# A change to a kernel

A Trainium2 kernel in raw Bass. Each change is traced through the code before it is run; then its result is given, and at the end why.

## The inputs

From the reference program:

~~~python
D_MODEL = 1024
BATCH = 1
SEQ = 512
DEPTH = 2
DEC_BATCH = 8
DEC_SEQ = 8
PAST_LEN = 256
PAGE_SIZE = 128
N_HEADS_A = 8
HEAD_DIM_A = 64
WIDTH_A = N_HEADS_A * HEAD_DIM_A
Q_BLOCK = 128
WIDTH_B = 512
N_BLOCKS_B = 8
BLOCK_B = WIDTH_B // N_BLOCKS_B
CONV_B = 4
LRU_C = 8.0
WIDTH_C = 512
CONV_C = 3
N_BRANCH = 3
FFN_HIDDEN = 2816
RMS_EPS = 1e-6
IN_SIZES = (WIDTH_A, WIDTH_A, WIDTH_A, N_HEADS_A, WIDTH_B, WIDTH_B, WIDTH_C, WIDTH_C, WIDTH_C, N_BRANCH * D_MODEL)
N_IN = 3 * WIDTH_A + N_HEADS_A + 2 * WIDTH_B + 3 * WIDTH_C + N_BRANCH * D_MODEL
N_MIX = WIDTH_A + WIDTH_B + WIDTH_C
kernel_name = 'fox_rglru_shortconv_macaron_step'
~~~

The reference program's inputs, by name, type and shape:

~~~text
x_prompt: float32 [1, 512, 1024]
x_sample: float32 [8, 8, 1024]
cache_k: float32 [20, 2, 128, 8, 64]
cache_v: float32 [20, 2, 128, 8, 64]
cache_logf: float32 [20, 2, 128, 8]
state_lru_h: float32 [8, 2, 512]
state_lru_conv: float32 [8, 2, 3, 512]
state_sc_conv: float32 [8, 2, 2, 512]
page_table: int32 [8, 2]
ffn1_norm: float32 [2, 1024]
ffn1_w_in: float32 [2, 1024, 5632]
ffn1_w_out: float32 [2, 2816, 1024]
mix_norm: float32 [2, 1024]
w_in: float32 [2, 1024, 7176]
b_forget: float32 [2, 8]
q_norm: float32 [2, 64]
k_norm: float32 [2, 64]
lru_conv_w: float32 [2, 4, 512]
lru_conv_b: float32 [2, 512]
lru_wa: float32 [2, 8, 64, 64]
lru_ba: float32 [2, 512]
lru_wx: float32 [2, 8, 64, 64]
lru_bx: float32 [2, 512]
lru_lambda: float32 [2, 512]
sc_conv_w: float32 [2, 3, 512]
w_branch: float32 [2, 1536, 1024]
w_out: float32 [2, 1024, 1024]
ffn2_norm: float32 [2, 1024]
ffn2_w_in: float32 [2, 1024, 5632]
ffn2_w_out: float32 [2, 2816, 1024]
~~~

## The kernel

This version passes the check below. Parts that the changes do not touch are left out, as marked.

~~~python
from contextlib import ExitStack
import concourse.bass as bass
import numpy as np
from concourse import mybir
F32 = mybir.dt.float32
F32R = mybir.dt.float32r
BF16 = mybir.dt.bfloat16
I32 = mybir.dt.int32
ALU = mybir.AluOpType
ACT = mybir.ActivationFunctionType
AX = mybir.AxisListType
P = 128
D = 1024
KD = D // P
DEPTH = 2
SEQ = 512
QB = SEQ // P
SB, ST = 8, 8
NS = SB * ST
N = SEQ + NS
HF = N // 2
H, HD = 8, 64
PAIRS = H // 2
WID = 512
FFN = 2816
EPS = 1e-6
PAGE = 128
NPG = 2
PAST = NPG * PAGE
N_IN = 3 * WID + H + 2 * WID + 3 * WID + 3 * D
COL_Q, COL_K, COL_V, COL_F = 0, WID, 2 * WID, 3 * WID
COL_BX = COL_F + H
COL_BY, COL_SB, COL_SC, COL_SX, COL_G = (COL_BX + WID * n for n in range(1, 6))
CONV_B, CONV_C = 4, 3
HB_, HC_ = CONV_B - 1, CONV_C - 1
STEP_B, STEP_C = HB_ + ST, HC_ + ST
UB, UC = HB_ + SEQ + SB * STEP_B, HC_ + SEQ + SB * STEP_C
XB, XCW = UB - HB_, UC - HC_
SB0, SC0 = HB_ + SEQ, HC_ + SEQ
R_CW, R_CB, R_BA, R_BX, R_LAM, R_SW, R_H0, R_CS, R_SS, NR = 0, 4, 5, 6, 7, 8, 11, 19, 43, 59
O_HP, O_CP, O_SP, O_HS, O_CS, O_SS, NO = 0, 1, 4, 6, 14, 38, 54
C_ID, C_ONE, C_BONE, C_IND, C_MREP, C_REP, C_SEL, C_M12 = 0, 128, 256, 384, 896, 960, 1088, 1104
C_KEEP = 1106
C_MD, C_MS = C_KEEP, C_KEEP + P
NCONST = C_KEEP + 2 * P
NEG = -1e30
F_W = 2 * H
X_LOADS, IN_LOADS = 3, 21
class Stage:
    def __init__(self, plan, steps, units, tiles):
        assert steps == 1 or (units % 2 == 0 and tiles % 4 == 0)
        self.steps, self.units, self.tiles = steps, units, tiles
        self.first_unit, self.first_tile = plan["units"], plan["tiles"]
        plan["units"] += steps * units
        plan["tiles"] += steps * tiles
        self.plan = plan
    def slot(self, k):
        return (self.first_tile + k) % 4
    def turn(self, k, layer, step=0):
        whole = self.plan["layer_tiles"] // 4
        return layer * whole + step * (self.tiles // 4) + (self.plan["before"] + self.first_tile + k) // 4
    def unit(self, k, layer, step=0):
        return layer * self.plan["layer_units"] + step * self.units + self.first_unit + k
    def unit_slot(self, k):
        return (self.first_unit + k) % 2
AHEAD = 3
PRE_TILES = 12
def make_plan():
    plan = {"units": 0, "tiles": 0, "before": PRE_TILES, "layer_tiles": 0, "layer_units": 0}
    s = {}
    def ffn(name):
        s[name + "norm"] = Stage(plan, 1, 0, 1)
        s[name] = []
        for pairs in (4, 4, 3):
            s[name].append((Stage(plan, pairs, 2, 4), Stage(plan, 2, 2, 4), 2 * pairs))
    ffn("ffn1")
    s["mixnorm"] = Stage(plan, 1, 0, 1)
    s["fv"] = Stage(plan, 1, 2, 8)
    s["pair"] = Stage(plan, PAIRS, 4, 24)
    s["state"] = Stage(plan, 1, 0, 1)
    s["merge"] = Stage(plan, 4, 6, 12)
    s["out"] = Stage(plan, 2, 2, 4)
    ffn("ffn2")
    plan["tiles_used"] = plan["tiles"]
    plan["tiles"] += -plan["tiles"] % 4
    plan["layer_tiles"], plan["layer_units"] = plan["tiles"], plan["units"]
    assert plan["units"] % 2 == 0
    return s, plan
def sequences(buf, first, step, at, n):
    return buf[:, first:first + SB * step].rearrange("p (s c) -> p s c", c=step)[:, :, at:at + n]
def one_each(buf, at):
    return buf[:, SB0:SB0 + SB * STEP_B].rearrange("p (s c) -> p s c", c=STEP_B)[:, :, at]
def build(nc, t_in, t_out):
    S, plan = make_plan()
    with ExitStack() as ctx:
        ctx.enter_context(nc.allow_non_contiguous_dma(reason="one value per partition: forget biases"))
        def sem(name):
            return ctx.enter_context(nc.semaphore(name))
        def sb(name, shape, dt=F32, where=ctx):
            return where.enter_context(nc.sbuf_tensor(name, shape, dt))
        ps = [ctx.enter_context(nc.psum_tensor(f"ps{i}", [P, 2, 512], F32)) for i in range(4)]
        x = sb("x", [P, KD, N])
        hh = sb("hh", [P, KD, N], F32R)
        hl = sb("hl", [P, KD, N], F32R)
        wraw = sb("wraw", [P, 2, KD * 256])
        whi = sb("whi", [P, 2, KD * P], F32R)
        wlo = sb("wlo", [P, 2, KD * P], F32R)
        const = sb("const", [P, C_KEEP])
        identb = sb("identb", [P, P], BF16)
        maskd = sb("maskd", [P, P], BF16)
        masks = sb("masks", [P, P], BF16)
        par_all = sb("par_all", [P, DEPTH, 4 * NR])
        gains = sb("gains", [P, DEPTH + 1, 26])
# ... lines 114 to 123 left out
        wfl = sb("wfl", [P, KD * F_W + P - F_W], F32R)
# ... lines 125 to 131 left out
            ah = sb("ah", [P, 8, N], F32R, m)
            al = sb("al", [P, 8, N], F32R, m)
# ... lines 134 to 176 left out
            ml = sb("ml", [P, KD, N], F32R, m)
        x_loaded = sem("x_loaded")
        in_loaded, pages_loaded = sem("in_loaded"), sem("pages_loaded")
        unit_loaded = [sem(f"unit_loaded{i}") for i in range(2)]
        hi_ready, lo_ready = sem("hi_ready"), sem("lo_ready")
        filled = [sem(f"filled{i}") for i in range(4)]
        freed = [sem(f"freed{i}") for i in range(4)]
# ... lines 184 to 189 left out
        wf_loaded, wf_hi, wf_ready = sem("wf_loaded"), sem("wf_hi"), sem("wf_ready")
# ... lines 191 to 203 left out
        def wait_apart(eng, what, value):
            if not isinstance(value, int):
                value = eng.snap(value)
                eng.compute_val(value)
            eng.wait_ge(pre_done, 1)
            eng.wait_ge(what, value)
        def cols(k):
            return ps[k][:, :, 0:HF]
        def chunk(buf, at):
            return buf[:, bass.ds(at, 1), :].rearrange("p a n -> p (a n)")
        def norm_gain(L, at):
            return gains[:, bass.ds(L, 1), bass.ds(at, 1)].rearrange("p l n -> p (l n)")
        def two(ap):
            return ap.rearrange("p (b n) -> p b n", b=2)
        def raw_tile(u, j, rowwise=False):
            if rowwise:
                return wraw[:, u, j * 4 * P:(j + 1) * 4 * P].rearrange("p (k c) -> p k c", c=P)
            return wraw[:, u, :].rearrange("p (k c) -> p k c", c=256)[:, :, j * P:(j + 1) * P]
        def split_tile(buf, j, rowwise=False):
            n = 4 if rowwise else KD
            return buf[:, j, 0:n * P].rearrange("p (k c) -> p k c", c=P)
        def ahead(st, k):
            k2 = k + 2
            rowwise = st is S["pair"] and k2 in (6, 7)
            return k2 // 2, k2 % 2, rowwise
        block = ctx.enter_context(nc.Block())
        @block.sync
        def _(sp):
            sp.dma_start(const[:, :], t_in["const_table"][:, 0:C_KEEP]).then_inc(x_loaded, 16)
            sp.dma_start(xin[:, 0:4, :], t_in["x_prompt"].rearrange("a (b p) d -> p (a b) d", p=P)).then_inc(x_loaded, 16)
            sp.dma_start(xin[0:NS, 4, :], t_in["x_sample"].rearrange("s t d -> (s t) d")).then_inc(x_loaded, 16)
            for n, name in enumerate(("ffn1_norm", "mix_norm", "ffn2_norm")):
                sp.dma_start(rowsg[8 * n:8 * n + 8, :, :], t_in[name].rearrange("l (k p) -> k l p", p=P)).then_inc(in_loaded, 16)
            for n, name in enumerate(("q_norm", "k_norm")):
                for e in range(2):
# ... lines 239 to 241 left out
            for name, r in (("lru_conv_b", R_CB), ("lru_ba", R_BA), ("lru_bx", R_BX), ("lru_lambda", R_LAM)):
                sp.dma_start(rows[r:r + 1, :, :], t_in[name].rearrange("(a l) n -> a l n", a=1)).then_inc(in_loaded, 16)
            sp.dma_start(rows[R_H0:R_H0 + SB, :, :], t_in["state_lru_h"]).then_inc(in_loaded, 16)
            for name, r, n in (("state_lru_conv", R_CS, HB_), ("state_sc_conv", R_SS, HC_)):
                for l in range(DEPTH):
                    sp.dma_start(rows[r:r + n * SB, l, :], t_in[name][:, l, :, :]).then_inc(in_loaded, 16)
            for e in range(2):
                sp.dma_start(bfor[H * e:H * (e + 1), :], t_in["b_forget"].rearrange("l h -> h l")).then_inc(in_loaded, 16)
            sp.dma_start(cmask[:, :], t_in["const_table"][:, C_KEEP:NCONST]).then_inc(in_loaded, 16)
            sp.dma_start(pages[:], t_in["page_table"].rearrange("s g -> (s g)").rearrange("(a n) -> a n", a=1)).then_inc(pages_loaded, 16)
            def load(st, k, L, i, *parts):
                n = st.unit(k, L, i)
                u = st.unit_slot(k)
                sp.wait_ge(lo_ready, n * 2 - 2 + AHEAD)
                at = 0
                for name, k0, kc, c0, nc_ in parts:
                    src = t_in[name].rearrange("l (k p) n -> l p k n", p=P)[bass.ds(L, 1), :, k0:k0 + kc, bass.ds(c0, nc_)]
                    width = sum(q[4] for q in parts)
                    dst = wraw[:, u, 0:KD * width].rearrange("p (k c) -> p k c", c=width)[:, 0:kc, at:at + nc_]
                    sp.dma_start(dst, src.rearrange("l p k n -> p (l k) n")).then_inc(unit_loaded[u], 32 // len(parts))
                    at += nc_
            def ffn(name, L):
                w1, w2 = name + "_w_in", name + "_w_out"
                done = 0
                for st_in, st_out, kc in S[name]:
                    with sp.Fori(0, st_in.steps) as i:
                        load(st_in, 0, L, i, (w1, 0, KD, i * 256 + done * P, 256))
                        load(st_in, 1, L, i, (w1, 0, KD, i * 256 + (done * P + FFN), 256))
                    with sp.Fori(0, 2) as i:
                        for k in range(2):
                            load(st_out, k, L, i, (w2, done, kc, i * 512 + 256 * k, 256))
                    if name == "ffn1" and done == 0:
                        past_forgets(L)
                    done += kc
            def past_forgets(L):
                norm = S["ffn1norm"]
                wait_apart(sp, filled[norm.slot(0)], norm.turn(0, L) + 1)
                sp.wait_ge(pages_loaded, 16)
                for s in range(SB):
                    for g in range(NPG):
                        page = sp.value_load(pages[0:1, s * NPG + g:s * NPG + g + 1], min_val=0, max_val=t_in["cache_k"].shape[0] - 1)
                        src = t_in["cache_logf"][bass.ds(page, 1), bass.ds(L, 1), :, :].rearrange("a b t h -> (a b t) h")
                        sp.dma_start(lfp[:, g, s * H:(s + 1) * H], src).then_inc(lfp_loaded, 16)
            with sp.Fori(0, DEPTH) as L:
                sp.wait_ge(wf_ready, L + 1)
                for e in range(2):
                    src = t_in["w_in"].rearrange("l (k p) n -> l p k n", p=P)[bass.ds(L, 1), :, :, COL_F:COL_F + H]
                    sp.dma_start(wfr[:, :, H * e:H * (e + 1)], src.rearrange("l p k n -> p (l k) n")).then_inc(wf_loaded, 16)
                ffn("ffn1", L)
                fv = S["fv"]
                for k in range(2):
                    load(fv, k, L, 0, ("w_in", 0, KD, COL_V + 256 * k, 256))
                pr = S["pair"]
                with sp.Fori(0, PAIRS) as p:
                    def pages_of(name):
                        for s in range(SB):
                            for g in range(NPG):
                                page = sp.value_load(pages[0:1, s * NPG + g:s * NPG + g + 1], min_val=0, max_val=t_in["cache_k"].shape[0] - 1)
                                src = t_in[name].rearrange("a l t h d -> a l t (h d)")[bass.ds(page, 1), bass.ds(L, 1), :, bass.ds(p * P, P)]
                                sp.dma_start(kv[:, s * NPG + g, :], src.rearrange("a b t n -> (a b t) n")).then_inc(kv_loaded, 16)
                    load(pr, 0, L, p, ("w_in", 0, KD, p * P + COL_Q, P), ("w_in", 0, KD, p * P + COL_K, P))
                    load(pr, 1, L, p, ("w_in", 0, KD, p * P + COL_BX, P), ("w_in", 0, KD, p * P + COL_BY, P))
                    load(pr, 2, L, p, ("w_in", 0, KD, p * P + COL_SC, P), ("w_in", 0, KD, p * P + COL_SX, P))
                    wait_apart(sp, filled[pr.slot(21)], pr.turn(21, L, p) - 5)
                    for j, name in enumerate(("lru_wa", "lru_wx")):
                        for e in range(2):
                            src = t_in[name][bass.ds(L, 1), bass.ds(p * 2 + e, 1), :, :].rearrange("a b i j -> (a b i) j")
                            sp.dma_start(wab[HD * e:HD * (e + 1), j, HD * e:HD * (e + 1)], src).then_inc(wab_loaded, 16)
                    pages_of("cache_k")
                    load(pr, 3, L, p, ("w_in", 0, KD, p * P + COL_SB, P))
                    wait_apart(sp, filled[pr.slot(8)], pr.turn(8, L, p) + 1)
                    pages_of("cache_v")
                mg = S["merge"]
                with sp.Fori(0, mg.steps) as i:
                    for b in range(3):
                        load(mg, 2 * b, L, i, ("w_in", 0, KD, i * 256 + (COL_G + D * b), 256))
                        load(mg, 2 * b + 1, L, i, ("w_branch", 4 * b, 4, i * 256, 256))
                with sp.Fori(0, 2) as i:
                    for k in range(2):
                        load(S["out"], k, L, i, ("w_out", 0, KD, i * 512 + 256 * k, 256))
                ffn("ffn2", L)
            sp.wait_ge(lo_ready, 2 * DEPTH * plan["layer_units"] - 2 + AHEAD)
            src = t_in["w_out"].rearrange("l (k p) n -> l p k n", p=P)[0, :, :, 0:256]
            sp.dma_start(wraw[:, 0, :].rearrange("p (k c) -> p k c", c=256), src).then_inc(unit_loaded[0], 32)
            post = DEPTH * plan["layer_tiles"] + PRE_TILES
            for b in range(5):
                sp.wait_ge(freed[(post + b) % 4], (post + b) // 4 + 1)
# ... lines 329 to 333 left out
            sp.wait_ge(v_stored, DEPTH * 32)
            sp.wait_ge(k_stored, DEPTH * PAIRS * 32)
            sp.wait_ge(lf_stored, DEPTH * 32)
            sp.wait_ge(f_stored, DEPTH * 96)
        @block.tensor
        def _(pe):
            def wait_psum(st, k, L, i=0):
                pe.wait_ge(freed[st.slot(k)], st.turn(k, L, i))
            def wait_weights(st, w, L, i=0):
                pe.wait_ge(lo_ready, st.unit(0, L, i) * 2 + (w + 1 + AHEAD))
            def project(slot, w, chunks, rhs_hi, rhs_lo, start=True, stop=True, before=None):
                for c, k in enumerate(chunks):
                    if before is not None:
                        before(c)
                    wh, wl = whi[:, w % 2, c * P:(c + 1) * P], wlo[:, w % 2, c * P:(c + 1) * P]
                    for n, (weights, rhs) in enumerate(((wh, rhs_hi), (wh, rhs_lo), (wl, rhs_hi))):
                        for half in range(2):
                            last = pe.matmul(ps[slot][:, half, 0:HF], weights, rhs[:, k, half * HF:(half + 1) * HF],
                                             start=(start and c == 0 and n == 0), stop=(stop and c == len(chunks) - 1 and n == 2))
                return last
            def plain(st, k, w, chunks, rhs_hi, rhs_lo, L, i=0, before=None):
                wait_weights(st, w, L, i)
                wait_psum(st, k, L, i)
                project(st.slot(k), w, chunks, rhs_hi, rhs_lo, before=before).then_inc(filled[st.slot(k)], 1)
            def norm(st, n, L):
                pe.wait_ge(sq_added, L * 24 + 8 * (n + 1))
                wait_psum(st, 0, L)
                for half in range(2):
                    last = pe.matmul(ps[st.slot(0)][:, half, 0:HF], ones, tmp[6][:, half * HF:half * HF + HF],
                                     start=True, stop=True)
                last.then_inc(filled[st.slot(0)], 1)
            def ffn(name, n, L):
                def chunk_ready(c):
                    pe.wait_ge(h_ready, L * 24 + (8 * n + c + 1))
                done = 0
                for st_in, st_out, kc in S[name]:
                    if done == 0:
                        plain(st_in, 0, 0, range(KD), hh, hl, L, 0, before=chunk_ready)
                        norm(S[name + "norm"], n, L)
                        for k in range(1, 4):
                            plain(st_in, k, k, range(KD), hh, hl, L, 0)
                    with pe.Fori(1 if done == 0 else 0, st_in.steps) as i:
                        for k in range(4):
                            plain(st_in, k, k, range(KD), hh, hl, L, i)
                    done += kc
                    wait_apart(pe, a_ready, L * 44 + (22 * (n // 2) + done))
                    with pe.Fori(0, 2) as i:
                        for k in range(4):
                            plain(st_out, k, k, range(kc), ah, al, L, i)
            pe.wait_ge(x_loaded, X_LOADS * 16)
            for c in range(KD):
                if c >= 4:
# ... lines 386 to 405 left out
            with pe.Fori(0, DEPTH) as L:
# ... lines 407 to 421 left out
                def values(u):
                    wait_weights(fv, 2 * u + 1, L)
                    for b in range(5):
# ... lines 425 to 427 left out
                        out = ps[fv.slot(k_)][:, b // 2 % 2, (b % 2) * 256:(b % 2) * 256 + 256]
                        tok = slice(b * P, b * P + P) if b < 4 else slice(N - P, N)
                        for k in range(KD):
                            rh = whi[:, :, k * P:(k + 1) * P]
                            rl = wlo[:, :, k * P:(k + 1) * P]
                            pe.matmul(out, hh[:, k, tok], rh, start=(k == 0), stop=False)
                            pe.matmul(out, hl[:, k, tok], rh, start=False, stop=False)
                            last = pe.matmul(out, hh[:, k, tok], rl, start=False, stop=(k == KD - 1))
# ... lines 436 to 531 left out
                    def weighted(e):
                        k = (18, 23)[e]
                        pe.wait_ge(freed[pr.slot(k)], pr.turn(k, L, p) + 1)
                        for kb in range(QB):
                            last = pe.matmul(ps[pr.slot(21)][HD * e:HD * (e + 1), 0, kb * P:SEQ], vp[:, kb, HD * e:HD * (e + 1)],
                                             probt[:, koffs[kb]:koffs[kb] + (QB - kb) * P], start=(kb == 0), stop=(kb == QB - 1),
                                             skip_group_check=True)
                        return last
# ... lines 540 to 597 left out
        def _(act):
            def wait_tile(st, k, L, i=0):
                act.wait_ge(filled[st.slot(k)], st.turn(k, L, i) + 1)
            def split_ahead(st, w, k, L, i=0):
                wait_tile(st, k, L, i)
                u, j, rowwise = ahead(st, w)
                base = st.first_unit + u
                slot = base % 2
                act.wait_ge(unit_loaded[slot], L * (plan["layer_units"] // 2 * 32) + i * (st.units // 2 * 32) + (base // 2 + 1) * 32)
                act.activation(split_tile(whi, j, rowwise), raw_tile(slot, j, rowwise), ACT.Copy).then_inc(hi_ready, 1)
            def root(st, L):
                wait_tile(st, 0, L)
                act.activation(two(tmp[6][:, 0:N]), cols(st.slot(0)), ACT.Sqrt, bias=eps[:, 0:1]).then_inc(freed[st.slot(0)], 1)
# ... lines 611 to 622 left out
            def ffn(name, n, L):
                root(S[name + "norm"], L)
                done = 0
                for part, (st_in, st_out, kc) in enumerate(S[name]):
                    with act.Fori(0, st_in.steps) as i:
                        for k in range(4):
                            split_ahead(st_in, k, k, L, i)
                            if k < 2:
                                act.wait_ge(freed[st_in.slot(k)], st_in.turn(k, L, i) + 1)
                                act.activation(tmp[k][:, 0:N], tmp[k][:, 0:N], ACT.Silu).then_inc(silu_ready, 1)
                    if part < 2:
                        update(st_out, None, L)
                    elif n == 0:
                        update(st_out, 8, L, L, 8)
                    else:
                        update(st_out, 24, L, L + 1)
                    done += kc
# ... lines 640 to 650 left out
            act.wait_ge(filled[1], 3)
            act.activation(gains[:, 0:DEPTH, :].rearrange("p l n -> p (l n)"), ps[1][:, 0, 0:52], ACT.Copy).then_inc(freed[1], 1)
            for g in (10, 11):
                act.wait_ge(filled[g % 4], g // 4 + 1)
                act.activation(small[:, 60:61], ps[g % 4][:, 0, 0:1], ACT.Copy).then_inc(freed[g % 4], 1)
                act.drain()
            act.drain()
            def first_weights(j):
                act.wait_ge(unit_loaded[0], 32)
                act.activation(split_tile(whi, j), raw_tile(0, j), ACT.Copy).then_inc(hi_ready, 1)
            first_weights(0)
            for c in range(KD):
                act.activation(hh[:, c, :], x[:, c, :], ACT.Copy, scale=gains[:, 0, c:c + 1]).then_inc(hh_ready, 1)
            first_weights(1)
            act.wait_ge(pre_done, 2)
            act.activation(spt[1][:], spt[0][:], ACT.Exp, scale=-1.0).then_inc(consts_ready, 1)
            with act.Fori(0, DEPTH) as L:
                act.wait_ge(wf_loaded, L * 32 + 32)
                act.activation(wfh[:, 0:KD * F_W], wfr[:, :, :].rearrange("p k c -> p (k c)"), ACT.Copy).then_inc(wf_hi, 1)
                ffn("ffn1", 0, L)
                root(S["mixnorm"], L)
                fv = S["fv"]
                act.wait_ge(absz_ready, L + 1)
                act.activation(tmp[3][0:F_W, 0:N], tmp[2][0:F_W, 0:N], ACT.Exp, scale=-1.0).then_inc(expz_ready, 1)
                split_ahead(fv, 0, 2, L)
                split_ahead(fv, 1, 2, L)
                wait_tile(fv, 3, L)
                act.activation(cs[:, 0:PAST], ps[fv.slot(3)][:, 0, 0:PAST], ACT.Copy)
                act.activation(small[:, 11:15], ps[fv.slot(3)][:, 1, :].rearrange("p (b n) -> p b n", n=P)[:, :, 0], ACT.Copy)
                act.activation(small[:, 15:16], ps[fv.slot(3)][:, 0, 2 * P:2 * P + 1], ACT.Copy).then_inc(freed[fv.slot(3)], 1)
                act.drain()
                for u in range(2):
                    k = (1, 4)[u]
                    wait_tile(fv, k, L)
                    if u:
                        split_ahead(fv, 2, 5, L)
                        split_ahead(fv, 3, 5, L)
                    for b in range(5):
                        if b == 4:
# ... lines 690 to 701 left out
                    def free(k):
                        return freed[pr.slot(k)]
# ... lines 704 to 803 left out
            for b in range(5):
                g = post + b
                act.wait_ge(filled[g % 4], g // 4 + 1)
                act.activation(yout[:, b, :], ps[g % 4][:, :, :].rearrange("p b n -> p (b n)"), ACT.Copy).then_inc(freed[g % 4], 1)
        @block.vector
        def _(dve):
            def wait_tile(st, k, L, i=0):
                dve.wait_ge(filled[st.slot(k)], st.turn(k, L, i) + 1)
            def split_ahead(st, w, L, i=0):
                u, j, rowwise = ahead(st, w)
                slot = (st.first_unit + u) % 2
                dve.wait_ge(hi_ready, st.unit(0, L, i) * 2 + (w + 3))
                dve.tensor_tensor(split_tile(wlo, j, rowwise), raw_tile(slot, j, rowwise), split_tile(whi, j, rowwise).bitcast(F32),
                                  ALU.subtract).then_inc(lo_ready, 1)
            def rstd(st, L):
                dve.wait_ge(freed[st.slot(0)], st.turn(0, L) + 1)
                dve.reciprocal(tmp[6][:, 0:N], tmp[6][:, 0:N])
                return dve.drain()
# ... lines 822 to 834 left out
            def ffn(name, n, L):
                rstd(S[name + "norm"], L)
                done = 0
                for part, (st_in, st_out, kc) in enumerate(S[name]):
                    with dve.Fori(0, st_in.steps) as i:
                        for k in range(4):
                            split_ahead(st_in, k, L, i)
                            wait_tile(st_in, k, L, i)
                            pf = tmp[k if k < 2 else 2 + k]
                            dve.tensor_tensor(two(pf[:, 0:N]), two(tmp[6][:, 0:N]), cols(st_in.slot(k)), ALU.mult)\
                                .then_inc(freed[st_in.slot(k)], 1)
                            if k < 2:
                                continue
                            j = i * 2 + (k - 2)
                            dve.drain()
                            dve.wait_ge(silu_ready, L * 44 + i * 2 + (22 * (n // 2) + done + k - 1))
                            dve.tensor_tensor(pf[:, 0:N], pf[:, 0:N], tmp[k - 2][:, 0:N], ALU.mult)
                            dve.drain()
                            dve.tensor_copy(chunk(ah, j), pf[:, 0:N])
                            dve.drain()
                            dve.tensor_tensor(chunk(al, j), pf[:, 0:N], chunk(ah, j).bitcast(F32), ALU.subtract).then_inc(a_ready, 1)
                    if part == 2:
                        update(st_out, L, 0.5, *((8, L, 8) if n == 0 else (24, L + 1)))
                    else:
                        update(st_out, L, 0.5)
                    done += kc
            def log1p(t, r, s, s2, acc, between=None):
                dve.tensor_scalar(r, t, 2.0, None, ALU.add)
                dve.drain()
                dve.reciprocal(r, r)
                dve.drain()
                dve.tensor_tensor(s, t, r, ALU.mult)
                dve.drain()
                dve.tensor_tensor(s2, s, s, ALU.mult)
                dve.drain()
                dve.tensor_scalar(acc, s2, 1.0 / 17, None, ALU.mult)
                for k in range(15, 1, -2):
                    if k == 7 and between:
                        between()
                    dve.drain()
                    dve.scalar_tensor_tensor(out=acc, in0=acc, scalar=1.0 / k, in1=s2, op0=ALU.add, op1=ALU.mult)
                dve.drain()
                dve.scalar_tensor_tensor(out=acc, in0=acc, scalar=1.0, in1=s, op0=ALU.add, op1=ALU.mult)
                dve.drain()
                dve.tensor_scalar(acc, acc, 2.0, None, ALU.mult)
                dve.drain()
            dve.memset(eps[:, 0:1], EPS)
            dve.memset(eps[:, 1:2], 2e-35)
            dve.memset(gains[:, DEPTH, :], 0.0)
            dve.memset(wfh[:, KD * F_W:].bitcast(F32), 0.0)
            dve.memset(wfl[:, KD * F_W:].bitcast(F32), 0.0)
            dve.memset(wab[:, :, :], 0.0)
            dve.memset(small[:], 0.0).then_inc(pre_done, 1)
            dve.memset(wlo[:, 0, 0:1].bitcast(F32), 0.0).then_inc(lo_ready, AHEAD)
            dve.memset(wlo[:, 0, 1:2].bitcast(F32), 0.0).then_inc(wf_ready, 1)
            dve.wait_ge(x_loaded, X_LOADS * 16)
            dve.wait_ge(in_loaded, IN_LOADS * 16)
            dve.tensor_copy(identb[:], ident)
            dve.tensor_copy(maskd[:], cmask[:, 0:P])
            dve.tensor_copy(masks[:], cmask[:, P:2 * P]).then_inc(consts_ready, 1)
            def first_weights(j):
                dve.wait_ge(hi_ready, j + 1)
                dve.tensor_tensor(split_tile(wlo, j), raw_tile(0, j), split_tile(whi, j).bitcast(F32), ALU.subtract).then_inc(lo_ready, 1)
            dve.wait_ge(freed[1], 3)
            first_weights(0)
            for c in range(KD):
                dve.wait_ge(hh_ready, c + 1)
                dve.scalar_tensor_tensor(out=hl[:, c, :], in0=x[:, c, :], scalar=gains[:, 0, c:c + 1], in1=hh[:, c, :].bitcast(F32),
                                         op0=ALU.mult, op1=ALU.subtract).then_inc(h_ready, 1)
            first_weights(1)
            dve.wait_ge(freed[0], 3)
            lam = par_all[:, :, :].rearrange("p l (t r) -> p l t r", r=NR)[:, :, :, R_LAM]
            dve.scalar_tensor_tensor(out=spt[0][:], in0=lam, scalar=-1.0, in1=lam, op0=ALU.mult, op1=ALU.max).then_inc(pre_done, 1)
# ... lines 908 to 915 left out
            with dve.Fori(0, DEPTH) as L:
# ... lines 917 to 921 left out
                dve.tensor_tensor(wfl[:, 0:KD * F_W], wfr[:, :, :].rearrange("p k c -> p (k c)"), wfh[:, 0:KD * F_W].bitcast(F32),
                                  ALU.subtract).then_inc(wf_ready, 1)
                dve.drain()
                dve.tensor_scalar(gain[:, 24:25], gain[:, 24:25], HD ** -0.5, None, ALU.mult)
                ffn("ffn1", 0, L)
                rstd(S["mixnorm"], L).then_inc(rstd_ready, 1)
                fv = S["fv"]
                dve.memset(cp[:], 0.0)
                dve.memset(rhss[0:NS, PAST:PAST + NS], 0.0)
                dve.memset(rhss[NS:P, :], 1.0)
                for q in qeo:
# ... lines 933 to 936 left out
                wait_tile(fv, 0, L)
                dve.tensor_tensor(two(z), ps[fv.slot(0)][0:F_W, :, 0:HF], two(tmp[6][0:F_W, 0:N]), ALU.mult).then_inc(freed[fv.slot(0)], 1)
                dve.drain()
                dve.tensor_scalar(z, z, bf[:, 0:1], None, ALU.add)
                dve.drain()
                dve.scalar_tensor_tensor(out=az, in0=z, scalar=-1.0, in1=z, op0=ALU.mult, op1=ALU.max).then_inc(absz_ready, 1)
                dve.wait_ge(expz_ready, L + 1)
                t1, t2, t3 = tmp[1][0:F_W, 0:N], tmp[4][0:F_W, 0:N], tmp[5][0:F_W, 0:N]
                def splits():
                    split_ahead(fv, 0, L)
                    split_ahead(fv, 1, L)
                log1p(ez, t1, t2, t3, az, between=splits)
                dve.scalar_tensor_tensor(out=lf[:], in0=z, scalar=0.0, in1=az, op0=ALU.min, op1=ALU.subtract).then_inc(logf_ready, 1)
                dve.drain()
                c0, c1 = tmp[0][0:F_W, 0:SEQ], tmp[1][0:F_W, 0:SEQ]
# ... lines 952 to 963 left out
                dve.tensor_tensor(cp[64:64 + F_W, :], c1, mid, ALU.subtract)
                dve.drain()
                dve.tensor_scalar(ck[:], cp[:], const[0:96, C_M12:C_M12 + 1], const[0:96, C_M12 + 1:C_M12 + 2], ALU.mult, ALU.add)
                split_ahead(fv, 2, L)
                split_ahead(fv, 3, L)
                wait_tile(fv, 6, L)
                dve.tensor_tensor(tmp[3][:, 0:NS], ps[fv.slot(6)][:, 0, 0:NS], const[:, C_MREP:C_MREP + NS], ALU.mult)\
# ... lines 971 to 973 left out
                dve.drain()
                dve.wait_ge(freed[fv.slot(3)], fv.turn(3, L) + 1)
                dve.tensor_tensor_scan(cs[:], kpt[:, 0:PAST + ST], cs[:], 0.0, ALU.mult, ALU.add)
                dve.drain()
# ... lines 978 to 982 left out
                with dve.Fori(0, PAIRS) as p:
                    it = L * PAIRS + p
                    def free(k):
                        return freed[pr.slot(k)]
# ... lines 987 to 1085 left out
                    A, I_, R_, T_, XC_ = tmp[0], tmp[1], tmp[4], tmp[5], tmp[3]
                    dve.wait_ge(gates_ready, it + 1)
                    dve.scalar_tensor_tensor(out=T_[:, 0:XB], in0=R_[:, 0:XB], scalar=1.0, in1=T_[:, 0:XB], op0=ALU.add, op1=ALU.mult)\
                        .then_inc(root_in, 1)
                    dve.tensor_tensor(I_[:, 0:XB], I_[:, 0:XB], XC_[:, 0:XB], ALU.mult)
                    wait_tile(pr, 20, L, p)
                    sbp = ps[pr.slot(20)]
                    oc = o[:, bass.ds(p + 8, 1), :].rearrange("p a n -> p (a n)")
                    dve.tensor_tensor(oc[:, 0:HF], uc[:, 0:HF], sbp[:, 0, 0:HF], ALU.mult)
# ... lines 1095 to 1220 left out
    part = r % 32
# ... lines 1222 to 1231 left out
_OUTS = [
# ... lines 1233 to 1238 left out
def kernel(**inputs):
# ... lines 1240 to 1246 left out
    t_in = {name[3:]: nc.dram_tensor(name, a.shape, _mybir.dt.from_np(a.dtype), kind="ExternalInput").ap()
            for name, a in arrays.items()}
    t_out = {name: nc.dram_tensor(f"out_{name}", shape, _mybir.dt.float32, kind="ExternalOutput").ap()
# ... lines 1250 to 1254 left out
~~~

## The check

Each version is built for the chip and then run in the instruction-level simulator with its race detector on. The run must end, and the outputs must be finite and agree with the reference within bounds. A version can fail by a data race, a semaphore race, a deadlock, NaN or inf, wrong values, a read of memory that it has not written, or a refusal by the build. The simulator fills memory that was never written with NaN and refuses most reads of bytes that still belong to an earlier tile.

## Change 1, to the kernel above

~~~diff
--- before.py
+++ after.py
@@ -49,6 +49,7 @@
 class Stage:
     def __init__(self, plan, steps, units, tiles):
         assert steps == 1 or (units % 2 == 0 and tiles % 4 == 0)
+        assert units % 2 == 0 and plan["units"] % 2 == 0
         self.steps, self.units, self.tiles = steps, units, tiles
         self.first_unit, self.first_tile = plan["units"], plan["tiles"]
         plan["units"] += steps * units
@@ -59,10 +60,11 @@
     def turn(self, k, layer, step=0):
         whole = self.plan["layer_tiles"] // 4
         return layer * whole + step * (self.tiles // 4) + (self.plan["before"] + self.first_tile + k) // 4
-    def unit(self, k, layer, step=0):
-        return layer * self.plan["layer_units"] + step * self.units + self.first_unit + k
-    def unit_slot(self, k):
-        return (self.first_unit + k) % 2
+    def weight(self, w, layer, step=0):
+        return (layer * self.plan["layer_units"] + step * self.units) * 2 + (self.first_unit * 2 + w)
+    def ring_turn(self, w, layer, step=0):
+        return layer * (self.plan["layer_units"] // 2) + step * (self.units // 2) + (self.first_unit * 2 + w) // RING
+RING = 4
 AHEAD = 3
 PRE_TILES = 12
 def make_plan():
@@ -102,9 +104,10 @@
         x = sb("x", [P, KD, N])
         hh = sb("hh", [P, KD, N], F32R)
         hl = sb("hl", [P, KD, N], F32R)
-        wraw = sb("wraw", [P, 2, KD * 256])
-        whi = sb("whi", [P, 2, KD * P], F32R)
-        wlo = sb("wlo", [P, 2, KD * P], F32R)
+        with ExitStack() as m:
+            wraw = sb("wraw", [P, RING, KD * P], F32, m)
+        wlo = sb("wlo", [P, RING, KD * P], F32R)
+        whi = sb("whi", [P, RING, KD * P], F32R)
         const = sb("const", [P, C_KEEP])
         identb = sb("identb", [P, P], BF16)
         maskd = sb("maskd", [P, P], BF16)
@@ -177,7 +180,7 @@
             ml = sb("ml", [P, KD, N], F32R, m)
         x_loaded = sem("x_loaded")
         in_loaded, pages_loaded = sem("in_loaded"), sem("pages_loaded")
-        unit_loaded = [sem(f"unit_loaded{i}") for i in range(2)]
+        tile_loaded = [sem(f"tile_loaded{i}") for i in range(RING)]
         hi_ready, lo_ready = sem("hi_ready"), sem("lo_ready")
         filled = [sem(f"filled{i}") for i in range(4)]
         freed = [sem(f"freed{i}") for i in range(4)]
@@ -215,17 +218,13 @@
             return gains[:, bass.ds(L, 1), bass.ds(at, 1)].rearrange("p l n -> p (l n)")
         def two(ap):
             return ap.rearrange("p (b n) -> p b n", b=2)
-        def raw_tile(u, j, rowwise=False):
-            if rowwise:
-                return wraw[:, u, j * 4 * P:(j + 1) * 4 * P].rearrange("p (k c) -> p k c", c=P)
-            return wraw[:, u, :].rearrange("p (k c) -> p k c", c=256)[:, :, j * P:(j + 1) * P]
-        def split_tile(buf, j, rowwise=False):
-            n = 4 if rowwise else KD
-            return buf[:, j, 0:n * P].rearrange("p (k c) -> p k c", c=P)
-        def ahead(st, k):
-            k2 = k + 2
-            rowwise = st is S["pair"] and k2 in (6, 7)
-            return k2 // 2, k2 % 2, rowwise
+        def part(buf, slot, chunks):
+            return buf[:, slot, 0:chunks * P]
+        def ahead(st, w):
+            w2 = w + AHEAD
+            if st is S["pair"] and w2 in (6, 7) or st is S["merge"] and w2 in (3, 6, 7, 10, 11):
+                return w2 % RING, 4
+            return w2 % RING, KD
         block = ctx.enter_context(nc.Block())
         @block.sync
         def _(sp):
@@ -249,27 +248,21 @@
                 sp.dma_start(bfor[H * e:H * (e + 1), :], t_in["b_forget"].rearrange("l h -> h l")).then_inc(in_loaded, 16)
             sp.dma_start(cmask[:, :], t_in["const_table"][:, C_KEEP:NCONST]).then_inc(in_loaded, 16)
             sp.dma_start(pages[:], t_in["page_table"].rearrange("s g -> (s g)").rearrange("(a n) -> a n", a=1)).then_inc(pages_loaded, 16)
-            def load(st, k, L, i, *parts):
-                n = st.unit(k, L, i)
-                u = st.unit_slot(k)
-                sp.wait_ge(lo_ready, n * 2 - 2 + AHEAD)
-                at = 0
-                for name, k0, kc, c0, nc_ in parts:
-                    src = t_in[name].rearrange("l (k p) n -> l p k n", p=P)[bass.ds(L, 1), :, k0:k0 + kc, bass.ds(c0, nc_)]
-                    width = sum(q[4] for q in parts)
-                    dst = wraw[:, u, 0:KD * width].rearrange("p (k c) -> p k c", c=width)[:, 0:kc, at:at + nc_]
-                    sp.dma_start(dst, src.rearrange("l p k n -> p (l k) n")).then_inc(unit_loaded[u], 32 // len(parts))
-                    at += nc_
+            def load(st, w, L, i, name, k0, kc, c0):
+                sp.wait_ge(hi_ready, st.weight(w, L, i) + 1)
+                src = t_in[name].rearrange("l (k p) n -> l p k n", p=P)[bass.ds(L, 1), :, k0:k0 + kc, bass.ds(c0, P)]
+                dst = wraw[:, w % RING, 0:kc * P].rearrange("p (k c) -> p k c", c=P)
+                sp.dma_start(dst, src.rearrange("l p k n -> p (l k) n")).then_inc(tile_loaded[w % RING], 16)
             def ffn(name, L):
                 w1, w2 = name + "_w_in", name + "_w_out"
                 done = 0
                 for st_in, st_out, kc in S[name]:
                     with sp.Fori(0, st_in.steps) as i:
-                        load(st_in, 0, L, i, (w1, 0, KD, i * 256 + done * P, 256))
-                        load(st_in, 1, L, i, (w1, 0, KD, i * 256 + (done * P + FFN), 256))
+                        for w in range(4):
+                            load(st_in, w, L, i, w1, 0, KD, i * 256 + ((done + w % 2) * P + w // 2 * FFN))
                     with sp.Fori(0, 2) as i:
-                        for k in range(2):
-                            load(st_out, k, L, i, (w2, done, kc, i * 512 + 256 * k, 256))
+                        for w in range(4):
+                            load(st_out, w, L, i, w2, done - (KD - kc), KD, i * 512 + P * w)
                     if name == "ffn1" and done == 0:
                         past_forgets(L)
                     done += kc
@@ -289,9 +282,10 @@
                     sp.dma_start(wfr[:, :, H * e:H * (e + 1)], src.rearrange("l p k n -> p (l k) n")).then_inc(wf_loaded, 16)
                 ffn("ffn1", L)
                 fv = S["fv"]
-                for k in range(2):
-                    load(fv, k, L, 0, ("w_in", 0, KD, COL_V + 256 * k, 256))
+                for w in range(4):
+                    load(fv, w, L, 0, "w_in", 0, KD, COL_V + P * w)
                 pr = S["pair"]
+                wait_apart(sp, filled[fv.slot(2)], fv.turn(2, L) + 1)
                 with sp.Fori(0, PAIRS) as p:
                     def pages_of(name):
                         for s in range(SB):
@@ -299,30 +293,33 @@
                                 page = sp.value_load(pages[0:1, s * NPG + g:s * NPG + g + 1], min_val=0, max_val=t_in["cache_k"].shape[0] - 1)
                                 src = t_in[name].rearrange("a l t h d -> a l t (h d)")[bass.ds(page, 1), bass.ds(L, 1), :, bass.ds(p * P, P)]
                                 sp.dma_start(kv[:, s * NPG + g, :], src.rearrange("a b t n -> (a b t) n")).then_inc(kv_loaded, 16)
-                    load(pr, 0, L, p, ("w_in", 0, KD, p * P + COL_Q, P), ("w_in", 0, KD, p * P + COL_K, P))
-                    load(pr, 1, L, p, ("w_in", 0, KD, p * P + COL_BX, P), ("w_in", 0, KD, p * P + COL_BY, P))
-                    load(pr, 2, L, p, ("w_in", 0, KD, p * P + COL_SC, P), ("w_in", 0, KD, p * P + COL_SX, P))
+                    for w, col in enumerate((COL_Q, COL_K, COL_BX, COL_BY, COL_SC, COL_SX)):
+                        load(pr, w, L, p, "w_in", 0, KD, p * P + col)
                     wait_apart(sp, filled[pr.slot(21)], pr.turn(21, L, p) - 5)
                     for j, name in enumerate(("lru_wa", "lru_wx")):
                         for e in range(2):
                             src = t_in[name][bass.ds(L, 1), bass.ds(p * 2 + e, 1), :, :].rearrange("a b i j -> (a b i) j")
                             sp.dma_start(wab[HD * e:HD * (e + 1), j, HD * e:HD * (e + 1)], src).then_inc(wab_loaded, 16)
                     pages_of("cache_k")
-                    load(pr, 3, L, p, ("w_in", 0, KD, p * P + COL_SB, P))
+                    for w in (6, 7):
+                        load(pr, w, L, p, "w_in", (w - 6) * 4, 4, p * P + COL_SB)
                     wait_apart(sp, filled[pr.slot(8)], pr.turn(8, L, p) + 1)
                     pages_of("cache_v")
                 mg = S["merge"]
                 with sp.Fori(0, mg.steps) as i:
                     for b in range(3):
-                        load(mg, 2 * b, L, i, ("w_in", 0, KD, i * 256 + (COL_G + D * b), 256))
-                        load(mg, 2 * b + 1, L, i, ("w_branch", 4 * b, 4, i * 256, 256))
+                        for w in range(2):
+                            load(mg, 4 * b + w, L, i, "w_in", 0, KD, i * 256 + (COL_G + D * b + P * w))
+                        for w in range(2):
+                            whole = b == 0 and w == 0
+                            load(mg, 4 * b + 2 + w, L, i, "w_branch", 4 * b, KD if whole else 4, i * 256 + P * w)
                 with sp.Fori(0, 2) as i:
-                    for k in range(2):
-                        load(S["out"], k, L, i, ("w_out", 0, KD, i * 512 + 256 * k, 256))
+                    for w in range(4):
+                        load(S["out"], w, L, i, "w_out", 0, KD, i * 512 + P * w)
                 ffn("ffn2", L)
-            sp.wait_ge(lo_ready, 2 * DEPTH * plan["layer_units"] - 2 + AHEAD)
-            src = t_in["w_out"].rearrange("l (k p) n -> l p k n", p=P)[0, :, :, 0:256]
-            sp.dma_start(wraw[:, 0, :].rearrange("p (k c) -> p k c", c=256), src).then_inc(unit_loaded[0], 32)
+            for w in range(AHEAD):
+                sp.wait_ge(hi_ready, 2 * DEPTH * plan["layer_units"] + w + 1)
+                sp.dma_start(wraw[:, w, :], t_in["w_out"][0, 0:P, :]).then_inc(tile_loaded[w], 16)
             post = DEPTH * plan["layer_tiles"] + PRE_TILES
             for b in range(5):
                 sp.wait_ge(freed[(post + b) % 4], (post + b) // 4 + 1)
@@ -340,21 +337,22 @@
             def wait_psum(st, k, L, i=0):
                 pe.wait_ge(freed[st.slot(k)], st.turn(k, L, i))
             def wait_weights(st, w, L, i=0):
-                pe.wait_ge(lo_ready, st.unit(0, L, i) * 2 + (w + 1 + AHEAD))
-            def project(slot, w, chunks, rhs_hi, rhs_lo, start=True, stop=True, before=None):
+                pe.wait_ge(lo_ready, st.weight(w, L, i) + 1)
+            def project(slot, w, chunks, rhs_hi, rhs_lo, start=True, stop=True, before=None, skip=0):
                 for c, k in enumerate(chunks):
                     if before is not None:
                         before(c)
-                    wh, wl = whi[:, w % 2, c * P:(c + 1) * P], wlo[:, w % 2, c * P:(c + 1) * P]
+                    at = slice((c + skip) * P, (c + skip + 1) * P)
+                    wh, wl = whi[:, w % RING, at], wlo[:, w % RING, at]
                     for n, (weights, rhs) in enumerate(((wh, rhs_hi), (wh, rhs_lo), (wl, rhs_hi))):
                         for half in range(2):
                             last = pe.matmul(ps[slot][:, half, 0:HF], weights, rhs[:, k, half * HF:(half + 1) * HF],
                                              start=(start and c == 0 and n == 0), stop=(stop and c == len(chunks) - 1 and n == 2))
                 return last
-            def plain(st, k, w, chunks, rhs_hi, rhs_lo, L, i=0, before=None):
+            def plain(st, k, w, chunks, rhs_hi, rhs_lo, L, i=0, before=None, skip=0):
                 wait_weights(st, w, L, i)
                 wait_psum(st, k, L, i)
-                project(st.slot(k), w, chunks, rhs_hi, rhs_lo, before=before).then_inc(filled[st.slot(k)], 1)
+                project(st.slot(k), w, chunks, rhs_hi, rhs_lo, before=before, skip=skip).then_inc(filled[st.slot(k)], 1)
             def norm(st, n, L):
                 pe.wait_ge(sq_added, L * 24 + 8 * (n + 1))
                 wait_psum(st, 0, L)
@@ -379,7 +377,7 @@
                     wait_apart(pe, a_ready, L * 44 + (22 * (n // 2) + done))
                     with pe.Fori(0, 2) as i:
                         for k in range(4):
-                            plain(st_out, k, k, range(kc), ah, al, L, i)
+                            plain(st_out, k, k, range(kc), ah, al, L, i, skip=KD - kc)
             pe.wait_ge(x_loaded, X_LOADS * 16)
             for c in range(KD):
                 if c >= 4:
@@ -428,8 +426,8 @@
                         out = ps[fv.slot(k_)][:, b // 2 % 2, (b % 2) * 256:(b % 2) * 256 + 256]
                         tok = slice(b * P, b * P + P) if b < 4 else slice(N - P, N)
                         for k in range(KD):
-                            rh = whi[:, :, k * P:(k + 1) * P]
-                            rl = wlo[:, :, k * P:(k + 1) * P]
+                            rh = whi[:, 2 * u:2 * u + 2, k * P:(k + 1) * P]
+                            rl = wlo[:, 2 * u:2 * u + 2, k * P:(k + 1) * P]
                             pe.matmul(out, hh[:, k, tok], rh, start=(k == 0), stop=False)
                             pe.matmul(out, hl[:, k, tok], rh, start=False, stop=False)
                             last = pe.matmul(out, hh[:, k, tok], rl, start=False, stop=(k == KD - 1))
@@ -600,11 +598,9 @@
                 act.wait_ge(filled[st.slot(k)], st.turn(k, L, i) + 1)
             def split_ahead(st, w, k, L, i=0):
                 wait_tile(st, k, L, i)
-                u, j, rowwise = ahead(st, w)
-                base = st.first_unit + u
-                slot = base % 2
-                act.wait_ge(unit_loaded[slot], L * (plan["layer_units"] // 2 * 32) + i * (st.units // 2 * 32) + (base // 2 + 1) * 32)
-                act.activation(split_tile(whi, j, rowwise), raw_tile(slot, j, rowwise), ACT.Copy).then_inc(hi_ready, 1)
+                slot, chunks = ahead(st, w)
+                act.wait_ge(tile_loaded[slot], st.ring_turn(w + AHEAD, L, i) * 16 + 16)
+                act.activation(part(whi, slot, chunks), part(wraw, slot, chunks), ACT.Copy).then_inc(hi_ready, 1)
             def root(st, L):
                 wait_tile(st, 0, L)
                 act.activation(two(tmp[6][:, 0:N]), cols(st.slot(0)), ACT.Sqrt, bias=eps[:, 0:1]).then_inc(freed[st.slot(0)], 1)
@@ -656,12 +652,13 @@
                 act.drain()
             act.drain()
             def first_weights(j):
-                act.wait_ge(unit_loaded[0], 32)
-                act.activation(split_tile(whi, j), raw_tile(0, j), ACT.Copy).then_inc(hi_ready, 1)
+                act.wait_ge(tile_loaded[j], 16)
+                act.activation(part(whi, j, KD), part(wraw, j, KD), ACT.Copy).then_inc(hi_ready, 1)
             first_weights(0)
             for c in range(KD):
                 act.activation(hh[:, c, :], x[:, c, :], ACT.Copy, scale=gains[:, 0, c:c + 1]).then_inc(hh_ready, 1)
-            first_weights(1)
+            for j in range(1, AHEAD):
+                first_weights(j)
             act.wait_ge(pre_done, 2)
             act.activation(spt[1][:], spt[0][:], ACT.Exp, scale=-1.0).then_inc(consts_ready, 1)
             with act.Fori(0, DEPTH) as L:
@@ -670,9 +667,9 @@
                 ffn("ffn1", 0, L)
                 root(S["mixnorm"], L)
                 fv = S["fv"]
+                split_ahead(fv, 0, 0, L)
                 act.wait_ge(absz_ready, L + 1)
                 act.activation(tmp[3][0:F_W, 0:N], tmp[2][0:F_W, 0:N], ACT.Exp, scale=-1.0).then_inc(expz_ready, 1)
-                split_ahead(fv, 0, 2, L)
                 split_ahead(fv, 1, 2, L)
                 wait_tile(fv, 3, L)
                 act.activation(cs[:, 0:PAST], ps[fv.slot(3)][:, 0, 0:PAST], ACT.Copy)
@@ -810,10 +807,9 @@
             def wait_tile(st, k, L, i=0):
                 dve.wait_ge(filled[st.slot(k)], st.turn(k, L, i) + 1)
             def split_ahead(st, w, L, i=0):
-                u, j, rowwise = ahead(st, w)
-                slot = (st.first_unit + u) % 2
-                dve.wait_ge(hi_ready, st.unit(0, L, i) * 2 + (w + 3))
-                dve.tensor_tensor(split_tile(wlo, j, rowwise), raw_tile(slot, j, rowwise), split_tile(whi, j, rowwise).bitcast(F32),
+                slot, chunks = ahead(st, w)
+                dve.wait_ge(hi_ready, st.weight(w + AHEAD, L, i) + 2)
+                dve.tensor_tensor(part(wlo, slot, chunks), part(wraw, slot, chunks), part(whi, slot, chunks).bitcast(F32),
                                   ALU.subtract).then_inc(lo_ready, 1)
             def rstd(st, L):
                 dve.wait_ge(freed[st.slot(0)], st.turn(0, L) + 1)
@@ -880,28 +876,27 @@
                 dve.drain()
             dve.memset(eps[:, 0:1], EPS)
             dve.memset(eps[:, 1:2], 2e-35)
-            dve.memset(gains[:, DEPTH, :], 0.0)
+            dve.memset(gains[:, DEPTH, :], 0.0).then_inc(hi_ready, 1)
             dve.memset(wfh[:, KD * F_W:].bitcast(F32), 0.0)
-            dve.memset(wfl[:, KD * F_W:].bitcast(F32), 0.0)
+            dve.memset(wfl[:, KD * F_W:].bitcast(F32), 0.0).then_inc(wf_ready, 1)
             dve.memset(wab[:, :, :], 0.0)
             dve.memset(small[:], 0.0).then_inc(pre_done, 1)
-            dve.memset(wlo[:, 0, 0:1].bitcast(F32), 0.0).then_inc(lo_ready, AHEAD)
-            dve.memset(wlo[:, 0, 1:2].bitcast(F32), 0.0).then_inc(wf_ready, 1)
             dve.wait_ge(x_loaded, X_LOADS * 16)
             dve.wait_ge(in_loaded, IN_LOADS * 16)
             dve.tensor_copy(identb[:], ident)
             dve.tensor_copy(maskd[:], cmask[:, 0:P])
             dve.tensor_copy(masks[:], cmask[:, P:2 * P]).then_inc(consts_ready, 1)
             def first_weights(j):
-                dve.wait_ge(hi_ready, j + 1)
-                dve.tensor_tensor(split_tile(wlo, j), raw_tile(0, j), split_tile(whi, j).bitcast(F32), ALU.subtract).then_inc(lo_ready, 1)
+                dve.wait_ge(hi_ready, j + 2)
+                dve.tensor_tensor(part(wlo, j, KD), part(wraw, j, KD), part(whi, j, KD).bitcast(F32), ALU.subtract).then_inc(lo_ready, 1)
             dve.wait_ge(freed[1], 3)
             first_weights(0)
             for c in range(KD):
                 dve.wait_ge(hh_ready, c + 1)
                 dve.scalar_tensor_tensor(out=hl[:, c, :], in0=x[:, c, :], scalar=gains[:, 0, c:c + 1], in1=hh[:, c, :].bitcast(F32),
                                          op0=ALU.mult, op1=ALU.subtract).then_inc(h_ready, 1)
-            first_weights(1)
+            for j in range(1, AHEAD):
+                first_weights(j)
             dve.wait_ge(freed[0], 3)
             lam = par_all[:, :, :].rearrange("p l (t r) -> p l t r", r=NR)[:, :, :, R_LAM]
             dve.scalar_tensor_tensor(out=spt[0][:], in0=lam, scalar=-1.0, in1=lam, op0=ALU.mult, op1=ALU.max).then_inc(pre_done, 1)
@@ -926,6 +921,7 @@
                 ffn("ffn1", 0, L)
                 rstd(S["mixnorm"], L).then_inc(rstd_ready, 1)
                 fv = S["fv"]
+                split_ahead(fv, 0, L)
                 dve.memset(cp[:], 0.0)
                 dve.memset(rhss[0:NS, PAST:PAST + NS], 0.0)
                 dve.memset(rhss[NS:P, :], 1.0)
@@ -943,7 +939,6 @@
                 dve.wait_ge(expz_ready, L + 1)
                 t1, t2, t3 = tmp[1][0:F_W, 0:N], tmp[4][0:F_W, 0:N], tmp[5][0:F_W, 0:N]
                 def splits():
-                    split_ahead(fv, 0, L)
                     split_ahead(fv, 1, L)
                 log1p(ez, t1, t2, t3, az, between=splits)
                 dve.scalar_tensor_tensor(out=lf[:], in0=z, scalar=0.0, in1=az, op0=ALU.min, op1=ALU.subtract).then_inc(logf_ready, 1)
@@ -1088,6 +1083,7 @@
                     dve.scalar_tensor_tensor(out=T_[:, 0:XB], in0=R_[:, 0:XB], scalar=1.0, in1=T_[:, 0:XB], op0=ALU.add, op1=ALU.mult)\
                         .then_inc(root_in, 1)
                     dve.tensor_tensor(I_[:, 0:XB], I_[:, 0:XB], XC_[:, 0:XB], ALU.mult)
+                    dve.drain()
                     wait_tile(pr, 20, L, p)
                     sbp = ps[pr.slot(20)]
                     oc = o[:, bass.ds(p + 8, 1), :].rearrange("p a n -> p (a n)")
~~~

### Trace

1. Hunks in diff order.
 - `Stage`: adds an evenness assert; `unit`/`unit_slot` become `weight`/`ring_turn`; `RING = 4`.
 - Buffers: `wraw`, `wlo`, `whi` become four slots of `KD * P`; `wraw` sits in a stack closed before `wlo` is allocated.
 - Semaphores: four `tile_loaded` replace two `unit_loaded`.
 - Helpers: `part`, and an `ahead` that looks three weights on.
 - SP: one DMA per weight, gated on `hi_ready`; a new wait on `fv` tile 2; three tail loads.
 - PE: `weight` counts, `w % RING`, `skip`, and slot pairs in `values`.
 - ACT/DVE: split waits; three first weights; the `fv` split 0 moved; `hi_ready` seeded, `wf_ready` moved, two `wlo` memsets gone; one drain added.

2. Space and aliasing. Before, per partition: `wraw` 2*2048*4 = 16384 bytes, `whi` and `wlo` 8192 each, total 32768. After: `wraw` 4*1024*4 = 16384, released, then `wlo` of the same size in its place, then `whi` 16384, total 32768. No growth. The raw tile and the low part therefore share bytes, and the subtract `part(wlo,…) = part(wraw,…) - part(whi,…)` works in place, each element onto itself. All operands are 4-byte in SBUF, and the instruction has two tensor inputs starting at partition 0, legal for VectorE. ACT's read of `wraw` comes before this write, through `hi_ready`.

3. Ring arithmetic. An FFN has (8+8+6)+3*4 = 34 units, so a layer has 34+2+16+24+4+34 = 114 units, 228 weights. Every stage starts at an even unit, so its first weight is a multiple of four and `w % RING` is the true slot. `ring_turn` per layer is 57 = 228/4. A pair step adds 4//2 = 2, for 8 weights; a merge step adds 3, for 12. The new assert holds, the norm stages adding 0 units.

4. Counts. DVE seeds `hi_ready` with 1; after split n it is n+2. Load n waits n+1, so load 0 needs the seed, load 1 needs split 0. DVE waits `weight(w + AHEAD) + 2`, its own weight's split. `lo_ready` is n+1 after weight n, as `wait_weights` asks. Can two increments meet the first SP wait? ACT's first increment needs `tile_loaded[0]`, whose DMA follows that wait; only the seed can meet it. The removed memsets supplied `lo_ready` 3, now absent from all printed waits, and `wf_ready` 1, now on the `wfl` memset.

5. Is load n safe against PE still reading `wlo` slot n%4, the same bytes? Load 4 waits `hi_ready >= 5`, i.e. split 3. Split 3 is `split_ahead(st_in, 0, 0)`, which first waits for the tile that uses weight 0. A matmul's increment fires on completion, and the Trainium skill's TensorE page says matmuls complete in program order. PE had waited for DVE's `lo_ready`, so DVE's write of slot 0 is ordered too. A middle weight, 100, waits on split 99, which waited on the tile of weight 96. The rule is general wherever split w waits on w's consumer.

6. The exception is `split_ahead(fv, 0, 0, L)`: it waits only tile 0, before `values(0)`. It writes `whi` slot 3, last read by the FFN's final output tile, older on PE than fv tile 0. Fine for slot 3. But load pair 0 into slot 0 asks just for this split. Could it overwrite `wlo` slot 0 while `values(0)` reads? The added `wait_apart(sp, filled[fv.slot(2)], fv.turn(2, L) + 1)` stands before the pair loop. `values` is partly left out, but ACT's `k = (1, 4)[u]` and the five token blocks put u=0 in tiles 1 and 2, so tile 2 ends the reading. Pair 1 then follows the split that waits tile 2; pairs 2 and 3 follow splits that wait tile 5.

7. Can that wait or the moved splits lock? All four fv loads are issued before it; weights 0 to 2 were split during the FFN's last update. ACT now waits tile 0 ahead of `absz_ready`, and DVE waits for that split before its own tile 0 wait. Tile 0 takes the forget weights, and `wf_ready` for them is given before the FFN. No printed need of PE's tile 0 lies after DVE's split.

8. Who writes each byte that is split?
 - FFN output, last group: done 16, kc 6, rows 14 to 21 of 22 loaded whole; `skip=2` puts row 16 with `ah` chunk 0.
 - Pair weights 6 and 7: four chunks loaded, four split.
 - Merge 3, 6, 7, 10, 11: four and four. Merge 2 is reached from pair w=7 (w2=10) or merge w=11 (w2=14), both `KD`; its load is `KD` by `whole`, rows 0 to 7 of 12. No stale chunk is read.

9. Columns. FFN input w=0..3: done, done+1, and both plus `FFN`, as the two 256-wide loads gave. `values` takes slots `2*u:2*u+2`, weights 0,1 then 2,3, a 256-wide moving operand.

10. Tail. `hi_ready >= 2*DEPTH*114 + w + 1` = 457, 458, 459. The last real split, index 455, gives 457. The three dummy loads fill slots 0 to 2 with 1024 columns each and serve the final splits.

11. Startup. `tile_loaded[j] >= 16` for j 0 to 2, each load released by the preceding split; ACT and DVE both run three. PE's weight 3 comes from `split_ahead(st_in, 0, 0)`, after tile 0 and the norm tile, neither needing it.

12. Pair order on SP. Load 5 waits K's consumer, load 6 BX's, load 7 BY's, and `cache_v` follows load 7. Split w=5 now needs the next pair's load 0, which lies behind the tile 8 wait. Could ACT stand there before tile 8 is filled? The PE and ACT pair bodies are left out. Printed, the SB tile is 20 and DVE needs the conv result `uc` beside it, which places SX before 20 but no closer. This stays open as a possible lock, without a printed line that makes one.

13. Names and the drain. `part` inside the FFN helpers is a local loop variable; `split_ahead` is another function and sees the helper. The extra `dve.drain()` follows the product into `I_` and only orders more. SP no longer follows `lo_ready`, but PE's fills needed `lo_ready`, so DVE's progress still reaches SP through ACT.

14. Weighing: no certain fault was found. The riskiest new access is the pair 0 DMA into bytes that `values(0)` reads as `wlo`, closed by the added wait on fv tile 2. The remaining doubt is a deadlock from pair prefetch order in the left-out body. The forecast is that the version passes.

Verdict before the run: it passes the check (chance of passing: 77 in 100).

### Result

The version passed the check. It also gave the right result on a Trainium2 chip.

## Why change 1 passed

A near version failed with a data race:

~~~text
RaceCondition: Single-core race (core 0)
WRITE(wraw) without proper synchronization with prior op READ(wlo) which is PE instruction #3299, but this WRITE is only synchronized with PE instructions through #3272. The current op is SDMA packets on HWDGE queue of SP (qSPDynamicHW) engines 0,1,2,3,4,5,6,7,8,9,10,11,12,13,14,15 (#115 on engine 0).
Prior Instruction I-3772 :  PE Matmult out=[dt.float32@ps3_set+256:[[1024, 128], [1, 256]]] in=[dt.float32r@wlo_set:[[4096, 128], [1024, 2], [1, 128]], dt.float32r@hh_set+128:[[4608, 128], [1, 128]]] start_tensor_calc=False stop_tensor_calc=False tile_size=(128, 128) tile_position=(0, 0) 
[cut]
~~~

From that version to this one:

~~~diff
--- before.py
+++ after.py
@@ -286,4 +286,5 @@
                     load(fv, w, L, 0, "w_in", 0, KD, COL_V + P * w)
                 pr = S["pair"]
+                wait_apart(sp, filled[fv.slot(2)], fv.turn(2, L) + 1)
                 with sp.Fori(0, PAIRS) as p:
                     def pages_of(name):
@@ -671,5 +672,4 @@
                 act.activation(tmp[3][0:F_W, 0:N], tmp[2][0:F_W, 0:N], ACT.Exp, scale=-1.0).then_inc(expz_ready, 1)
                 split_ahead(fv, 1, 2, L)
-                split_ahead(fv, 2, 2, L)
                 wait_tile(fv, 3, L)
                 act.activation(cs[:, 0:PAST], ps[fv.slot(3)][:, 0, 0:PAST], ACT.Copy)
@@ -681,4 +681,5 @@
                     wait_tile(fv, k, L)
                     if u:
+                        split_ahead(fv, 2, 5, L)
                         split_ahead(fv, 3, 5, L)
                     for b in range(5):
@@ -940,5 +941,4 @@
                 def splits():
                     split_ahead(fv, 1, L)
-                    split_ahead(fv, 2, L)
                 log1p(ez, t1, t2, t3, az, between=splits)
                 dve.scalar_tensor_tensor(out=lf[:], in0=z, scalar=0.0, in1=az, op0=ALU.min, op1=ALU.subtract).then_inc(logf_ready, 1)
@@ -960,4 +960,5 @@
                 dve.drain()
                 dve.tensor_scalar(ck[:], cp[:], const[0:96, C_M12:C_M12 + 1], const[0:96, C_M12 + 1:C_M12 + 2], ALU.mult, ALU.add)
+                split_ahead(fv, 2, L)
                 split_ahead(fv, 3, L)
                 wait_tile(fv, 6, L)
@@ -1083,4 +1084,5 @@
                         .then_inc(root_in, 1)
                     dve.tensor_tensor(I_[:, 0:XB], I_[:, 0:XB], XC_[:, 0:XB], ALU.mult)
+                    dve.drain()
                     wait_tile(pr, 20, L, p)
                     sbp = ps[pr.slot(20)]
~~~

`wraw` is allocated in a stack that closes before `wlo` is, so the two share bytes. A weight load therefore overwrites the low part of the slot's earlier weight.

The usual gate is `sp.wait_ge(hi_ready, st.weight(w, L, i) + 1)`: load n follows split n-1, which normally waits for the consumer of weight n-4. The `fv` stage breaks this. `split_ahead(fv, 0, 0, L)` waits only for tile 0, yet it releases pair load 0 into slot 0, which `values(0)` reads through `wlo[:, 2 * u:2 * u + 2, ...]`.

`wait_apart(sp, filled[fv.slot(2)], fv.turn(2, L) + 1)` before the pair loop keeps it right: no pair load is issued until tile 2, the last of `values(0)`, is filled.

The near version lacks that line. It also runs `split_ahead(fv, 2, 2, L)` where this version waits for tile 5. That split releases pair load 2 into slot 2, which `values(1)` reads, so it is a second hazard and not the one reported. The PE read in its message fits `values(0)`: `wlo` with no offset over two slots, `hh` at +128 (b=1), and `ps3` at +256, where 70 + 1 = 71 and 71 % 4 = 3, so tile 1. The DMA was ordered after PE only through #3272, and the read is #3299. The message does not name the load. Pair load 1 follows a split that waits for tile 2, so by the printed gates pair load 0 is the one that can meet a read of slots 0 and 1 in tile 1.

The rule that a write must be ordered after earlier readers of the same bytes comes from the message, and the aliasing from the code. The Trainium skill's TensorE page says matmuls end in program order, so tile 2's increment covers tile 1. The chip result is separate evidence.

The trace in hindsight. The forecast was right. Step 6 decided it: it found pair load 0 released by a split that waits only for tile 0, and closed it with the added wait. The near version's message confirms that hazard.

Step 11 is false in "each load released by the preceding split": load 0 is released by the seed increment of `hi_ready`, and only loads 1 and 2 by splits 0 and 1.

The recounts hold: 114 units, 228 weights, 57 ring turns, tail waits 457, 458 and 459.

Step 5's middle trip rests on left-out lines: weight 100 is pair step 3, w=4, whose ACT code is not printed. Steps 6 and 7 lean on the partly left-out `values` and `update`. Step 12 left a possible deadlock open; the completed run settles it for this version.

To carry over. When a landing buffer is made to share bytes with an operand that PE reads, trace for each load which consumer its gate really waits for, and look hardest at the stage where a split is moved ahead of that consumer.
